# A change to a kernel

A Trainium2 kernel in Tile. Each change is traced through the code before it is run; then its result is given, and at the end why.

## The inputs

From the reference program:

~~~python
D_MODEL = 2048
BATCH = 1
SEQ = 256
DEPTH = 1
CHUNK = 64
D_MIX = D_MODEL
A_WIDTH = D_MIX // 4
A_HEAD_DIM = 128
A_HEADS = A_WIDTH // A_HEAD_DIM
A_BLOCK = 128
B_WIDTH = D_MIX // 4
POOL_WINDOWS = (2, 4, 8, 16)
POOL_GROUPS = len(POOL_WINDOWS)
B_GROUP = B_WIDTH // POOL_GROUPS
C_WIDTH = D_MIX - A_WIDTH - B_WIDTH
C_HEAD_DIM = 128
C_HEADS = C_WIDTH // C_HEAD_DIM
Q_BLOCK = 128
N_IN = 2 * A_WIDTH + B_WIDTH + 3 * C_WIDTH + C_HEADS
SPLITS = (A_WIDTH, 2 * A_WIDTH, 2 * A_WIDTH + B_WIDTH,
          2 * A_WIDTH + B_WIDTH + C_WIDTH, 2 * A_WIDTH + B_WIDTH + 2 * C_WIDTH,
          2 * A_WIDTH + B_WIDTH + 3 * C_WIDTH)
N_EXPERTS = 16
N_GROUPS = 4
EXPERTS_PER_GROUP = N_EXPERTS // N_GROUPS
TOPK_GROUP = 1
TOP_K = 2
D_EXPERT = D_MODEL // 2
MOE_BLOCK = 128
EPS = 1e-6
kernel_name = 'hybrid_gmlp_pool_fox_moe_encoder'
_drawn_inputs = setup_inputs
def setup_inputs(seed: int = 0) -> dict:
    key = jax.random.key(seed)
    ks = jax.random.split(key, 24)
    f32 = jnp.float32
    L, D = DEPTH, D_MODEL
    def nrm(k, shape, scale):
        return jax.random.normal(k, shape, f32) * scale
    return {
        'x': nrm(ks[0], (BATCH, SEQ, D), 1.0),
        'c': nrm(ks[1], (BATCH, D), 1.0),
        'w_ada': nrm(ks[2], (L, D, 6 * D), 0.5 * D ** -0.5),
        'b_ada': nrm(ks[3], (L, 6 * D), 0.02),
        'g_mix': 1.0 + nrm(ks[4], (L, D), 0.02),
        'g_ffn': 1.0 + nrm(ks[5], (L, D), 0.02),
        'w_in': nrm(ks[6], (L, D, N_IN), D ** -0.5),
        'a_ws': nrm(ks[7], (L, A_HEADS, A_BLOCK, A_BLOCK), 0.5 * A_BLOCK ** -0.5),
        'a_bs': 1.0 + nrm(ks[8], (L, A_HEADS, A_BLOCK), 0.02),
        'a_vg': 1.0 + nrm(ks[9], (L, A_HEADS, A_HEAD_DIM), 0.02),
        'b_w': nrm(ks[10], (L, POOL_GROUPS, B_GROUP, B_GROUP), B_GROUP ** -0.5),
        'b_scale': 1.0 + nrm(ks[11], (L, B_WIDTH), 0.02),
        'c_qg': 1.0 + nrm(ks[12], (L, C_HEAD_DIM), 0.02),
        'c_kg': 1.0 + nrm(ks[13], (L, C_HEAD_DIM), 0.02),
        'c_bf': jnp.linspace(0.0, 5.0, C_HEADS, dtype=f32)[None, :] + nrm(ks[14], (L, C_HEADS), 0.1),
        'w_out': nrm(ks[15], (L, D_MIX, D), D_MIX ** -0.5),
        'w_router': nrm(ks[16], (D, N_EXPERTS), D ** -0.5),
        'b_router': nrm(ks[17], (N_EXPERTS,), 0.01),
        'e_gate': nrm(ks[18], (L, N_EXPERTS, D, D_EXPERT), D ** -0.5),
        'e_up': nrm(ks[19], (L, N_EXPERTS, D, D_EXPERT), D ** -0.5),
        'e_down': nrm(ks[20], (L, N_EXPERTS, D_EXPERT, D), D_EXPERT ** -0.5),
    }
def setup_inputs(seed=0):
    import zlib
    import numpy as np
    out = dict(_drawn_inputs(seed))
    spreads = {}
    factors = {'g_mix': 7.895,
     'a_bs': 22.892,
     'a_vg': 48.471,
     'b_scale': 16.396,
     'c_qg': 64.0,
     'c_kg': 16.547,
     'g_ffn': 8.0,
     'b_router': 8.0}
    for name, (base, spread) in spreads.items():
        noise = np.random.default_rng([zlib.crc32(name.encode()), seed]).standard_normal(out[name].shape)
        drawn = base * np.exp(spread * noise) if base else spread * noise
        out[name] = __import__('jax').numpy.asarray(drawn.astype(out[name].dtype))
    for name, factor in factors.items():
        out[name] = (out[name] * factor).astype(out[name].dtype)
    return out
~~~

## The kernel

This version passes the check below. Parts that the changes do not touch are left out, as marked.

~~~python
from collections import deque
from contextlib import ExitStack
import numpy as np
import concourse.bass as bass
import concourse.bacc as bacc
import concourse.tile as tile
from concourse import mybir
from concourse.bass import ds
from concourse.bass_utils import run_bass_kernel_spmd
F32 = mybir.dt.float32
F32R = mybir.dt.float32r
I32 = mybir.dt.int32
PSUM = bass.MemoryType.PSUM
AF = mybir.ActivationFunctionType
OP = mybir.AluOpType
AX = mybir.AxisListType
SP = mybir.EngineType.SP
DVE = mybir.EngineType.DVE
T, D, FE, NE = 256, 2048, 1024, 16
KD = D // 128
N_IN = 4616
EPS = 1e-6
BIG = 4096.0
NEG = -1e30
ZU, ZV, ZP, ZQ, ZK, ZA, NZ = 0, 512, 1024, 1536, 2560, 3584, 4608
PRM = {}
_o = 0
for _n, _w in (("c", 16), ("bcol", 64), ("gmix", 16), ("gffn", 16), ("wfz", 128), ("bs", 4), ("bscale", 4), ("qg", 1),
               ("kg", 1), ("bf", 8), ("br", 16),
               ("wr", 256), ("vg", 512), ("wsT", 512), ("bw", 512)):
    PRM[_n] = (_o, _w)
    _o += _w
NPRM = _o
PRM_SMALL = PRM["wr"][0]
CAPS = [128] * 3 + [64] * 6 + [32] * 6 + [0]
ORDER = [9, 0, 3, 10, 1, 4, 11, 2, 5, 12, 6, 7, 13, 8, 14]
RING = 6
LOOK = 2
LOOK_ALL = 2
RING_MORE = 3
RING_LAST = 3
CHUNKS = [(0, 2), (2, 2), (4, 4), (8, 4), (12, 4)]
PLAN = [["n", "n", "n", "n0", "1h"], ["nn", "nn", "nn", "nn0", "1h"]] + \
    [["n", "n", "nm", "nn", "n", "n", "n0", "m", "1h"]] * 2
LAST = ["mwm", "mwm", "mwm", "mwam", "amwam", "mmwamm", "ammamm", "ammamgmx", "ammvamm", "ammsammpammtmm"]
G2 = [0, 1, 1, 1]
G2_LAST = (0, 0)
NG2 = 4
GAB = 2
RINGW = 2048
WSPLIT, WSO = "GGGGG", "G"
G1_AHEAD = 0
NORM = "GG"
M1A, M1B, M2A, M2B, G1 = "PPVV", "PPPP", "PPPP", "PPPP", "PVVV"
def body(tc, x_d, prm_d, bg_d, wada_d, win_d, wout_d, eg_d, eu_d, ed_d, out_d):
    nc = tc.nc
    root = ExitStack()
    root.enter_context(tc.manual_schedule())
    def pool(name, bufs=1, side=None, space=None):
        s = ExitStack()
        kw = {} if space is None else {"space": space}
        p = s.enter_context(tc.tile_pool(name=name, bufs=bufs, side=side, **kw))
        return p, s
    cst, s_cst = pool("cst")
    ringp, s_ring = pool("ring")
    small, s_small = pool("small", 2)
    ring_tiles = deque(ringp.tile([128, RINGW], F32, name=f"ring{i}") for i in range(RING))
    def ring():
        ring_tiles.rotate(-1)
        return ring_tiles[-1]
    todo = deque()
    def run_first():
        f, x, _ = todo.popleft()
        f(x) if x is not None else f()
    def step(prep, run, split=False):
        todo.append((run, prep(), split))
        while sum(p for _, _, p in todo) > LOOK or sum(x is not None for _, x, _ in todo) > LOOK_ALL:
            run_first()
    def then(f):
        todo.append((f, None, False)) if todo else f()
    def flush():
        while todo:
            run_first()
    V, S, G, E = nc.vector, nc.scalar, nc.gpsimd, nc.tensor
    def mm(out, lhsT, rhs, start=True, stop=True):
        E.matmul(out, lhsT=lhsT, rhs=rhs, start=start, stop=stop, skip_group_check=True)
    def split(hi, lo, src, eng=None):
        S.copy(hi, src)
        (eng or V).tensor_tensor(lo, src, hi.bitcast(F32), op=OP.subtract)
    def mm3(P, xh, xl, wh, wl, start, stop):
        mm(P, xh, wh, start, False)
        mm(P, xl, wh, False, False)
        mm(P, xh, wl, False, stop)
    c1, s_c1 = pool("c1", 1, side="right")
    prm1 = cst.tile([128, PRM_SMALL], F32, name="prm1")
    nc.scalar.dma_start(prm1, prm_d[:, :PRM_SMALL])
    prm2 = c1.tile([128, NPRM - PRM_SMALL], F32, name="prm2")
    def par(n):
        o, w = PRM[n]
        return prm1[:, o:o + w] if o < PRM_SMALL else prm2[:, o - PRM_SMALL:o - PRM_SMALL + w]
    xa = cst.tile([128, 2, D], F32, name="xa")
    for h in range(2):
        nc.sync.dma_start(xa[:, h, :], x_d[128 * h:128 * h + 128, :])
    jp = c1.tile([128, 256], F32, name="jp")
    G.iota(jp, pattern=[[1, 256]], base=0, channel_multiplier=-1, allow_small_or_imprecise_dtypes=True)
    ident = cst.tile([128, 128], F32, name="ident")
    V.tensor_scalar(ident, jp[:, :128], 0.0, None, op0=OP.is_equal)
    tri = c1.tile([128, 256], F32, name="tri")
    V.tensor_scalar(tri, jp, 0.0, None, op0=OP.is_ge)
    stri = c1.tile([128, 128], F32, name="stri")
    V.tensor_scalar(stri, jp[:, :128], 0.0, None, op0=OP.is_gt)
    ones = c1.tile([128, 128], F32, name="ones")
    V.memset(ones, 1.0)
    sel = cst.tile([128, 128], F32, name="sel")
    V.memset(sel, 0.0)
    for j in range(4):
        V.memset(sel[32 * j:32 * j + 1, :], 1.0)
    sel8 = c1.tile([128, 8], F32, name="sel8")
    V.tensor_copy(sel8, ident[:, 0:8])
    for j in range(1, 4):
        V.tensor_tensor(sel8, sel8, ident[:, 32 * j:32 * j + 8], op=OP.add)
    maskb = c1.tile([128, 256], F32, name="maskb")
    V.memset(maskb[:, :128], 0.0)
    V.tensor_scalar(maskb[:, 128:], jp[:, :128], 0.0, NEG, op0=OP.is_gt, op1=OP.mult)
    psA, s_psA = pool("psA", 1, space=PSUM)
    psM, s_psM = pool("psM", 3, space=PSUM)
    psT, s_psT = pool("psT", 1, space=PSUM)
    accs = [psA.tile([128, 512], F32, name=f"ada{i}") for i in range(2)]
    for a in accs:
        V.memset(a, 0.0)
    lgp = psA.tile([128, 512], F32, name="lgp")
# ... lines 132 to 134 left out
    def pm():
        return psM.tile([128, 512], F32, name="pm")
    tbanks = deque(psT.tile([128, 512], F32, name=f"pt{i}") for i in range(2))
    def pt():
        tbanks.rotate(-1)
        return tbanks[-1]
    bgt = cst.tile([8, 512], F32, name="bgt")
    nc.scalar.dma_start(bgt, bg_d.rearrange("a (q n) -> (a q) n", n=512))
    cact = cst.tile([128, KD], F32, name="cact")
    S.activation(cact, par("c"), AF.Silu)
    def ada_load(sec, k0, nk, g):
        n = 128 * nk
        r = RINGW // n
        w = ring().rearrange("p (k n) -> p k n", n=n)
        nc.sync.dma_start(w, wada_d[128 * r * g:128 * r * (g + 1), sec * D + 128 * k0:sec * D + 128 * k0 + n]
                          .rearrange("(k p) n -> p k n", p=128))
        return w
    def ada_parts(sec, k0, nk, after, acc, bias=None):
        P = accs[acc]
        r = 16 // nk
        ng = KD // r
        def one(g):
            def prep():
                return ada_load(sec, k0, nk, g)
            def run(w):
                for j in range(r):
                    k, t = r * g + j, j % 4
                    mm(P[32 * t:32 * t + 1, :128 * nk], cact[:, k:k + 1], w[:, j, :], start=k < 4,
                       stop=k >= KD - 4 and (t > 0 or bias is None))
                if g == ng - 1 and bias is not None:
                    mm(P[0:1, :], ident[0:8, bias:bias + 1], bgt, start=False)
                if g == ng - 1:
                    after(P)
            return prep, run
        return [one(g) for g in range(ng)]
    def sum_parts(sec, k0, nk, after, eng, tile_of, bias=None):
# ... lines 171 to 173 left out
        def one(g):
            def prep():
                w = ada_load(sec, k0, nk, g)
                if g == 0:
                    buf.append(tile_of()[:, :128 * nk])
                return w
            def run(w):
# ... lines 181 to 188 left out
                if g == ng - 1:
                    if bias is not None:
                        eng.scalar_tensor_tensor(a[0:8, :], bgt, ident[0:8, bias:bias + 1], a[0:8, :],
                                                 op0=OP.mult, op1=OP.add)
                    after(a)
            return prep, run
        return [one(g) for g in range(ng)]
    def steps(parts):
        return [lambda p=p: step(*p) for p in parts]
    def rows(P, nk):
        r4 = wk.tile([128, 512], F32, name="r4")[:, :128 * nk]
        S.copy(r4, P[:, :128 * nk])
        return r4
    def cols(r4, s, nk):
        p = pt()
        for m in range(nk):
            mm(p[:, m:m + 1], r4[:, 128 * m:128 * m + 128], s[:, 0:1])
        return p
    mod = cst.tile([128, 4, KD], F32, name="mod")
    bcol = par("bcol").rearrange("p (a k) -> p a k", a=4)
    def shift(i, k0, nk, p):
        s = slice(k0, k0 + nk)
        V.tensor_tensor(mod[:, i, s], p[:, 0:nk], bcol[:, i, s], op=OP.add)
    def scale(i, k0, nk, p, gain):
        s = slice(k0, k0 + nk)
        V.tensor_tensor(mod[:, i, s], p[:, 0:nk], bcol[:, i, s], op=OP.add)
        V.scalar_tensor_tensor(mod[:, i, s], mod[:, i, s], 1.0, par(gain)[:, s], op0=OP.add, op1=OP.mult)
    def rsqrt(out, ss, n, shape, name):
        v = small.tile(shape, F32, name=name + "v")
        t = small.tile(shape, F32, name=name + "t")
        V.tensor_scalar(v, ss, 1.0 / n, EPS, op0=OP.mult, op1=OP.add)
        S.activation(out, v, AF.Ln)
        S.activation(out, out, AF.Exp, scale=-0.5)
        V.tensor_tensor(t, out, out, op=OP.mult)
        V.tensor_tensor(t, t, v, op=OP.mult)
        V.tensor_scalar(t, t, -0.5, 1.5, op0=OP.mult, op1=OP.add)
        V.tensor_tensor(out, out, t, op=OP.mult)
    pb, s_pb = pool("pb", 1, side="right")
    hTs = [pb.tile([128, 2, 4, T], F32R, name=f"hT{i}") for i in range(2)]
    ylo = pb.tile([128, KD, T], F32R, name="ylo")
    def yhi(k):
        return hTs[0][:, (k - 8) // 4, k % 4, :] if k >= 8 else hTs[1][:, k // 4, k % 4, :]
    hp, s_hp = pool("hp", LOOK + 1, side="right")
    pa, s_pa = pool("pa")
    z = pa.tile([128, 2, NZ], F32, name="z")
    band0 = pa.tile([128, 4, 256], F32, name="band0")
    band1 = pa.tile([128, 4, 128], F32, name="band1")
    wk, s_wk = pool("wk", 2)
    ssx = cst.tile([128, 2], F32, name="ssx")
    for h in range(2):
        S.activation(hTs[h].rearrange("p a k t -> p (a k t)"), xa[:, h, :], AF.Square, accum_out=ssx[:, h:h + 1])
    rsx = cst.tile([128, 2], F32, name="rsx")
    rsqrt(rsx, ssx, D, [128, 2], "rx")
    diag = pa.tile([128, 2, 128], F32, name="diag")
    for h in range(2):
        V.tensor_scalar(diag[:, h, :], ident, rsx[:, h:h + 1], None, op0=OP.mult)
    def band(g):
        w = (2, 4, 8, 16)[g]
        rc = wk.tile([128, T], F32, name="hf")
        G.iota(rc, pattern=[[1, 256]], base=1, channel_multiplier=0, allow_small_or_imprecise_dtypes=True)
        V.tensor_scalar(rc, rc, float(w), None, op0=OP.min)
        V.reciprocal(rc, rc)
        V.scalar_tensor_tensor(rc, jp, float(w), rc, op0=OP.is_lt, op1=OP.mult)
        G.tensor_tensor(band0[:, g, :], rc, tri, op=OP.mult)
        G.tensor_tensor(band0[:, g, :128], band0[:, g, :128], ident, op=OP.subtract)
        rc = wk.tile([128, T], F32, name="hf")
        V.tensor_scalar(rc[:, :128], jp[:, :128], float(w), 1.0 / w, op0=OP.is_lt, op1=OP.mult)
        G.tensor_tensor(band1[:, g, :], rc[:, :128], tri[:, :128], op=OP.mult)
        G.tensor_tensor(band1[:, g, :], band1[:, g, :], ident, op=OP.subtract)
    wfz = par("wfz").rearrange("p (k e) -> p k e", e=8)
    def hbuf(q):
        return hTs[(len(CHUNKS) - q) % 2]
    def make_h(q):
# ... lines 262 to 264 left out
        for c in range(nk):
            k = k0 + c
            p = pt()
            for h in range(2):
                mm(p[:, 128 * h:128 * h + 128], xa[:, h, 128 * k:128 * k + 128], diag[:, h, :])
            t = wk.tile([128, T], F32, name="hf")
            V.tensor_scalar(t, p[:, :T], mod[:, 1, k:k + 1], mod[:, 0, k:k + 1], op0=OP.mult, op1=OP.add)
            split(hq[:, 0, c, :], hq[:, 1, c, :], t)
            if late is not None:
                late()
            def late(k=k, t=t):
                o = 32 * (k % 4)
                mm(fzp[o:o + 8, :], wfz[:, k, :], t, start=k < 4, stop=k >= KD - 4)
        todo.insert(1, (late, None, False)) if todo else late()
    PIECES = ["q1", "k1", "va1", "q2", "k2", "va2", "v", "u", "p"]
    PCOL = {"va2": ZA + 512, "q1": ZQ, "k1": ZK, "va1": ZA, "q2": ZQ + 512, "k2": ZK + 512,
            "v": ZV, "u": ZU, "p": ZP}
    SMALL = [(ZQ, 1024), (ZK, 1024), (ZA, 1024), (ZU, 1024), (ZP, 512)]
    def halves(src, engs, xs, banks, first, last, after):
        buf = []
        def one(a):
            def prep():
                if a == 0:
                    w = ring().rearrange("p (k n) -> p k n", k=4)
                    nc.sync.dma_start(w, src.rearrange("(k p) n -> p k n", p=128))
                    buf.append(w)
                hl = hp.tile([128, 2, 2, 512], F32R, name="whl")
                split(hl[:, 0], hl[:, 1], buf[0][:, 2 * a:2 * a + 2, :], engs[a])
                return hl
            def run(hl):
                P = banks()
                for h in range(2):
                    for c in range(2):
                        xh, xl = xs(2 * a + c, h)
                        mm3(P[h], xh, xl, hl[:, 0, c, :], hl[:, 1, c, :], first and a + c == 0, last and a + c == 2)
                if a == 1:
                    after(P)
# ... lines 302 to 304 left out
    def put(q, c0, P):
        for h in range(2):
            dst = z[:, h, c0:c0 + 512]
            if q == 0:
                S.copy(dst, P[h])
            else:
                V.tensor_tensor(dst, dst, P[h], op=OP.add)
    def hpart(q, c, h):
        hq, s = hbuf(q), slice(128 * h, 128 * h + 128)
        return hq[:, 0, c, s], hq[:, 1, c, s]
    WS = [{"V": V, "G": G}[c] for c in WSPLIT]
    def piece(q, name):
        c0 = PCOL[name]
        k0 = 128 * CHUNKS[q][0]
        P = []
        def banks():
            if not P:
                P.extend([pm(), pm()])
            return P
        halves(win_d[k0:k0 + 512, c0:c0 + 512], (V, WS[q]), lambda c, h: hpart(q, c, h), banks, True, True,
               lambda P: put(q, c0, P))
    def small_piece(q, c0, n):
        k0 = 128 * CHUNKS[q][0]
        buf = []
        def one(a):
            def prep():
                if a == 0:
                    w = ring()[:, :2 * n].rearrange("p (k n) -> p k n", k=2)
                    nc.sync.dma_start(w, win_d[k0:k0 + 256, c0:c0 + n].rearrange("(k p) n -> p k n", p=128))
                    buf.append(w)
                hl = hp.tile([128, 2, 2, 512], F32R, name="whl")
                split(hl[:, 0], hl[:, 1], buf[0][:, :, 512 * a:512 * a + 512], (V, WS[q])[a])
                return hl
            def run(hl):
                P = [pm(), pm()]
                for h in range(2):
                    for c in range(2):
                        mm3(P[h], *hpart(q, c, h), hl[:, 0, c, :], hl[:, 1, c, :], c == 0, c == 1)
                put(q, c0 + 512 * a, P)
            step(prep, run, True)
        for a in range(n // 512):
            one(a)
    hold = {}
    def col_mod(sec, i, chunk, gain=None, eng=None):
        k0, nk = chunk
        def fin(r, s):
            p = cols(r, s, nk)
            shift(i, k0, nk, p) if gain is None else scale(i, k0, nk, p, gain)
        def after(P):
            r4 = rows(P, nk)
            hold[i] = lambda: fin(r4, sel)
        def after_sum(a):
            hold[i] = lambda: fin(a, ones)
        if eng is None:
            return steps(ada_parts(sec, k0, nk, after, 0 if sec < 2 else 1))
        return steps(sum_parts(sec, k0, nk, after_sum, eng, lambda: wk.tile([128, 512], F32, name="ga", bufs=GAB)))
    for f in col_mod(0, 0, CHUNKS[0]) + col_mod(1, 1, CHUNKS[0], "gmix"):
        f()
    flush()
    hold[0]()
    hold[1]()
    make_h(0)
    nlf = pa.tile([128, 2, 8], F32, name="nlf")
    Fq = pa.tile([128, 2, 8], F32, name="Fq")
    fst = {}
    def forget_a():
        fs = wk.tile([128, 256], F32, name="hf")
        V.tensor_copy(fs, fzp)
        zf = pt()
        for h in range(2):
            mm(zf[:, 8 * h:8 * h + 8], fs[:, 128 * h:128 * h + 128], sel8)
        a = wk.tile([128, 2, 8], F32, name="fa")
        b = wk.tile([128, 2, 8], F32, name="fb")
# ... lines 378 to 381 left out
        S.activation(b, b, AF.Exp)
        S.activation(b, b, AF.Ln, bias=1.0)
        V.tensor_scalar(a, a, -1.0, 0.0, op0=OP.mult, op1=OP.max)
        V.tensor_tensor(nlf, a, b, op=OP.add)
    def forget_b():
        p = pt()
        mm(p[:, 0:8], tri[:, :128], nlf[:, 0, :])
        mm(p[:, 8:16], tri[:, :128], nlf[:, 1, :], stop=False)
        mm(p[:, 8:16], ones, nlf[:, 0, :], start=False)
        V.tensor_scalar(Fq, p[:, :16].rearrange("p (h e) -> p h e", h=2), -1.0, None, op0=OP.mult)
    sqj = wk.tile([128, 128], F32, name="sqj", bufs=1)
    sst = {}
    def squares(key, i, n, c0):
        if key not in sst:
            sst[key] = wk.tile([128, n, 2, 4], F32, name="ss" + key, bufs=1)
        for h in range(2):
            for e in range(4):
                S.activation(sqj, z[:, h, c0 + 128 * e:c0 + 128 * e + 128], AF.Square,
                             accum_out=sst[key][:, i, h, e:e + 1])
    def roots(key):
        ss = sst[key]
        r = wk.tile(list(ss.shape), F32, name="hr" + key, bufs=1)
        rsqrt(r, ss, 128, list(ss.shape), "hr" + key)
        sst[key] = r
    def norm(key, i, c0, engs):
        for h in range(2):
            v = z[:, h, c0:c0 + 512].rearrange("p (e d) -> p e d", e=4)
            engs[h].tensor_tensor(v, v, sst[key][:, i, h, :, None].to_broadcast([128, 4, 128]), op=OP.mult)
    NE_QK = tuple({"V": V, "G": G}[c] for c in NORM)
    qgs = pa.tile([128, 1], F32, name="qgs")
    V.tensor_scalar(qgs, par("qg"), 128.0 ** -0.5, None, op0=OP.mult)
    QK, SS, PT = {}, {}, {}
    def att_a(hd):
        p = pt()
        for i, c0 in enumerate((ZQ, ZK)):
            for h in range(2):
                E.transpose(p[:, 256 * i + 128 * h:256 * i + 128 * h + 128],
                            z[:, h, c0 + 128 * hd:c0 + 128 * hd + 128], ident)
        qk = wk.tile([128, 512], F32, name="qk")
        S.activation(qk[:, :256], p[:, :256], AF.Identity, scale=qgs)
        V.tensor_scalar(qk[:, 256:], p[:, 256:], par("kg"), None, op0=OP.mult)
        QK[hd] = qk
    def att_b(hd):
        qk = QK.pop(hd)
        p = pt()
        lb = [nlf[:, h, hd:hd + 1].to_broadcast([128, 128]) for h in range(2)]
        mm(p[:, 0:128], qk[:, 0:128], qk[:, 256:384], stop=False)
        mm(p[:, 0:128], lb[0], tri[:, :128], start=False)
        mm(p[:, 128:384], qk[:, 128:256], qk[:, 256:512], stop=False)
        mm(p[:, 128:384], lb[0], tri, start=False, stop=False)
        mm(p[:, 256:384], lb[1], tri[:, :128], start=False)
        s = wk.tile([128, 384], F32, name="s")
        V.scalar_tensor_tensor(s[:, :128], p[:, :128], Fq[:, 0, hd:hd + 1], maskb[:, 128:], op0=OP.add, op1=OP.add)
        V.scalar_tensor_tensor(s[:, 128:], p[:, 128:384], Fq[:, 1, hd:hd + 1], maskb, op0=OP.add, op1=OP.add)
        nm = wk.tile([128, 4], F32, name="nm")
        V.tensor_reduce(nm[:, 0:1], s[:, :128], AX.X, OP.max, negate=True)
        V.tensor_reduce(nm[:, 1:2], s[:, 128:], AX.X, OP.max, negate=True)
        S.activation(s[:, :128], s[:, :128], AF.Exp, bias=nm[:, 0:1], accum_out=nm[:, 2:3])
        S.activation(s[:, 128:], s[:, 128:], AF.Exp, bias=nm[:, 1:2], accum_out=nm[:, 3:4])
# ... lines 441 to 444 left out
    def att_c(hd):
        s = SS.pop(hd)
        p = pt()
        for i in range(3):
            E.transpose(p[:, 128 * i:128 * i + 128], s[:, 128 * i:128 * i + 128], ident)
        t = wk.tile([128, 384], F32, name="ptr")
        S.copy(t, p[:, :384])
        PT[hd] = t
    def att_d(hd):
        t = PT.pop(hd)
        c0 = ZA + 128 * hd
        p = pt()
        mm(p[:, :256], z[:, 0, c0:c0 + 128], t[:, :256], stop=False)
        mm(p[:, 128:256], z[:, 1, c0:c0 + 128], t[:, 256:], start=False)
        split(yhi(8 + hd), ylo[:, 8 + hd, :], p[:, :256])
    def att_step(i):
        for f, d in ((att_a, 0), (att_b, 1), (att_c, 2), (att_d, 3)):
            if 0 <= i - d < 8:
                f(i - d)
    wsT = par("wsT").rearrange("p (h t) -> p h t", h=4)
    def gm_gelu():
        G.memset(wsT[64:128, :, 0:64], 0.0)
        for c0 in (ZV, ZU):
            for h in range(2):
                S.activation(z[:, h, c0:c0 + 512], z[:, h, c0:c0 + 512], AF.Gelu_apprx_tanh)
    def gm_v():
        roots("v")
        norm("v", 0, ZV, (V, G))
        vg = par("vg").rearrange("p (e d) -> p e d", e=4)
        for h in range(2):
            v = z[:, h, ZV:ZV + 512].rearrange("p (e d) -> p e d", e=4)
            (V, G)[h].tensor_tensor(v, v, vg, op=OP.mult)
    def gm_sp():
        bs = par("bs")
        for e in range(4):
            p = pm()
            mm(p[:, :256], wsT[:, e, :], z[:, :, ZV + 128 * e:ZV + 128 * e + 128])
            u = z[:, :, ZU + 128 * e:ZU + 128 * e + 128]
            V.scalar_tensor_tensor(u, p[:, :256].rearrange("p (h d) -> p h d", h=2), bs[:, e:e + 1], u,
                                   op0=OP.add, op1=OP.mult)
    def gm_t():
        for e in range(4):
            p = pm()
            for h in range(2):
                E.transpose(p[:, 128 * h:128 * h + 128], z[:, h, ZU + 128 * e:ZU + 128 * e + 128], ident)
            split(yhi(e), ylo[:, e, :], p[:, :256])
    bw = par("bw").rearrange("p (g e) -> p g e", g=4)
    def pool_mix():
        bsc = par("bscale")
        ds_ = []
        for g in range(5):
            if g < 4:
                c0 = ZP + 128 * g
                p = pm()
                mm(p[:, :256], z[:, 0, c0:c0 + 128], band0[:, g, :], stop=False)
                mm(p[:, 128:256], z[:, 1, c0:c0 + 128], band1[:, g, :], start=False)
                d = wk.tile([128, 256], F32, name="hf")
                V.tensor_copy(d, p[:, :256])
# ... lines 503 to 510 left out
    def ENG(c):
        return {"P": None, "V": V, "G": G}[c]
# ... lines 513 to 520 left out
    def mods(n):
        for _ in range(min(n, len(mod2))):
            f, c = mod2.popleft()
            if c is not None:
                f0 = hold_next(c)
                f()
                then(f0)
            else:
                f()
    def hold_next(c):
        return lambda: hold[c]()
    last = len(CHUNKS) - 1
    for q in range(last):
# ... lines 534 to 536 left out
        for i in range(len(SMALL if half else PIECES)):
            if half:
                small_piece(q, *SMALL[i])
            else:
                piece(q, PIECES[i])
            if q == 0 and i < 4:
                then(lambda i=i: band(i))
            for c in PLAN[q][i]:
                if c == "m":
                    mods(1)
                elif c == "n":
                    nxt.popleft()()
                elif c == "h":
                    then(lambda q=q: make_h(q + 1))
                else:
                    then(lambda c=int(c): hold[c]())
        if q == 0:
            nc.scalar.dma_start(prm2, prm_d[:, PRM_SMALL:])
# ... lines 555 to 565 left out
    def att(n):
        for _ in range(min(n, len(steps_a))):
            then(lambda i=steps_a.popleft(): att_step(i))
    for i, order in enumerate(LAST):
        if i < len(PIECES):
            piece(last, PIECES[i])
        for c in order:
            if c == "a":
                att(1)
            elif c == "m":
                mods(1)
            elif c == "w":
                for f in work.get(PIECES[i], ()):
                    then(f)
            else:
                then(named[c])
    att(11)
    mods(len(mod2))
    flush()
    while tbanks[-1] is not accs[0]:
        tbanks.rotate(-1)
    tbanks.pop()
    V.memset(accs[0], 0.0)
    s_wk.close()
    s_pa.close()
    ring2, s_ring2 = pool("ring2")
    ring_tiles.extend(ring2.tile([128, RINGW], F32, name=f"ringm{i}") for i in range(RING_MORE))
    wk2, s_wk2 = pool("wk2", 2)
    ss1 = cst.tile([128, 2, 4], F32, name="ss1")
    def gate_args(sec, q, out):
        return sec, 4 * q, 4, lambda P: S.copy(out, P), q % 2, 4 * (sec // 3) + q
    wr = par("wr").rearrange("p (k e) -> p k e", e=16)
    wra = wk2.tile([128, KD, 16], F32, name="wra", bufs=1)
    V.tensor_tensor(wra, wr, mod[:, 3, :, None].to_broadcast([128, KD, 16]), op=OP.mult)
    lconst = wk2.tile([128, 16], F32, name="lconst", bufs=1)
    def logit_const():
        p = pt()
        for k in range(KD):
            mm(p[0:1, :16], mod[:, 2, k:k + 1], wr[:, k, :], start=k == 0, stop=k == KD - 1)
        S.copy(lconst[0:1, :], p[0:1, :16])
        p = pt()
        mm(p[:, :16], ones[0:1, :], lconst[0:1, :])
        S.copy(lconst, p[:, :16])
    mm(lgp.rearrange("p h e -> p (h e)"), maskb[:, :128], ident[:, :32], stop=False)
    rt, s_rt = pool("rt")
    def rtile(shape, name):
        return rt.tile(shape, F32, name=name)
    io512 = rtile([128, 512], "io512")
    G.iota(io512, pattern=[[1, 512]], base=0, channel_multiplier=0, allow_small_or_imprecise_dtypes=True)
    iow = {}
    for w in (128, 64, 32):
        iow[w] = cst.tile([128, 128], F32, name=f"iow{w}")
        G.iota(iow[w], pattern=[[0, 128 // w], [1, w]], base=0, channel_multiplier=0,
               allow_small_or_imprecise_dtypes=True)
    ioR = rtile([128, 16, 16], "ioR")
    G.iota(ioR, pattern=[[1, 16], [0, 16]], base=0, channel_multiplier=0, allow_small_or_imprecise_dtypes=True)
    ioE = rtile([128, 16, 16], "ioE")
    G.iota(ioE, pattern=[[0, 16], [1, 16]], base=0, channel_multiplier=0, allow_small_or_imprecise_dtypes=True)
    rev = rtile([128, 16], "rev")
    G.iota(rev, pattern=[[-1, 16]], base=16, channel_multiplier=0, allow_small_or_imprecise_dtypes=True)
    triE = rtile([128, 16, 16], "triE")
    V.tensor_tensor(triE, ioE, ioR, op=OP.is_lt)
    capR = rtile([128, 16], "capR")
    o = 0
    for w in (128, 64, 32, 0):
        n = CAPS.count(w)
        V.memset(capR[:, o:o + n], float(w))
        o += n
    limR = rtile([128, 16], "limR")
    V.tensor_scalar(limR, capR, -1.0, 512.0, op0=OP.mult, op1=OP.add)
    WO = (V, {"V": V, "G": G}[WSO])
    def wout_steps(n, Ps):
        def banks():
            if not Ps:
                Ps.extend([pm(), pm()])
            return Ps
        def one(g):
            def xs(c, h):
                k, s = 4 * g + c, slice(128 * h, 128 * h + 128)
                return yhi(k)[:, s], ylo[:, k, s]
            return lambda: halves(wout_d[512 * g:512 * g + 512, 512 * n:512 * n + 512], WO, xs, banks,
                                  g == 0, g == 3, lambda P: None)
        return [one(g) for g in range(4)]
    def x1_block(n, Ps, g1):
        for h in range(2):
            t = wk2.tile([128, 512], F32, name="xg")
            V.tensor_tensor(t, Ps[h], g1, op=OP.mult)
            xs = xa[:, h, 512 * n:512 * n + 512]
            (V if h else G).tensor_tensor(xs, xs, t, op=OP.add)
            S.activation(t, xs, AF.Square, accum_out=ss1[:, h, n:n + 1])
    x1T = {}
    def logit_a(n):
        x1T[n] = []
        for a in range(2):
            p = pt()
            for c in range(2):
                for h in range(2):
                    k = 4 * n + 2 * a + c
                    E.transpose(p[:, 256 * c + 128 * h:256 * c + 128 * h + 128], xa[:, h, 128 * k:128 * k + 128], ident)
            t = wk2.tile([128, 512], F32, name="x1T", bufs=2)
            if a:
                S.copy(t, p)
            else:
                V.tensor_copy(t, p)
            x1T[n].append(t)
    def logit_b(n):
        for a in range(2):
            for c in range(2):
                for h in range(2):
                    k = 4 * n + 2 * a + c
                    mm(lgp[:, h, :], x1T[n][a][:, 256 * c + 128 * h:256 * c + 128 * h + 128], wra[:, k, :],
                       start=False, stop=k == KD - 1)
    def g1_bc(n):
        p = pt()
        mm(p, sel if n == 0 or G1[n] == "P" else ones, r4s[n])
        g1 = wk2.tile([128, 512], F32, name="g1")
        S.copy(g1, p)
        return g1
    def grow():
        return wk2.tile([128, 512], F32, name="grow", bufs=2)
    def grow2():
        return wk2.tile([128, 512], F32, name="grow2", bufs=4)
    def g1_steps(n):
        r4s.append(grow())
        if n == 0:
            S.copy(r4s[0], g1_first[0])
            return []
        if G1[n] == "P":
            return steps(ada_parts(*gate_args(2, n, r4s[n])))
        return steps(sum_parts(2, 4 * n, 4, lambda a: None, ENG(G1[n]), lambda: r4s[n], n))
    r4s = []
    g1q = deque()
    def g1_load(n):
        for _ in range(n):
            while not g1q and len(r4s) < 4:
                g1q.extend(g1_steps(len(r4s)))
            if g1q:
                g1q.popleft()()
    g1_load(G1_AHEAD)
    r2, g2p, g1s = [], deque(), {}
    def g2_run(n):
        for _ in range(min(n, len(g2p))):
            step(*g2p.popleft())
    for n in range(4):
        Ps = []
        ws = wout_steps(n, Ps)
        for g in range(4):
            ws[g]()
            g1_load(1)
            if n == 3 and g == 0:
                r2 += [grow2() for _ in range(4)]
                for q in range(4):
                    g2p.extend(ada_parts(*gate_args(5, q, r2[q])))
            if n == 3:
                for _ in range(G2[g]):
                    step(*g2p.popleft())
            if n == 0 and g == 3:
                then(logit_const)
            if g == 1 and n > 0:
                then(lambda n=n: logit_a(n - 1))
            if g == 2:
                then(lambda n=n: g1s.__setitem__(n, g1_bc(n)))
                if n > 0:
                    then(lambda n=n: logit_b(n - 1))
        then(lambda n=n, Ps=Ps: x1_block(n, Ps, g1s[n]))
    g2_run(G2_LAST[0])
    flush()
    logit_a(3)
    g2_run(G2_LAST[1])
    flush()
    logit_b(3)
    ssum = cst.tile([128, 2], F32, name="ssum")
    V.tensor_reduce(ssum, ss1, AX.X, OP.add)
    rs1 = cst.tile([128, 2], F32, name="rs1")
    rsqrt(rs1, ssum, D, [128, 2], "r1")
    B3 = [128, 2, 16]
    sc = rtile(B3, "sc")
    for h in range(2):
        V.scalar_tensor_tensor(sc[:, h, :], lgp[:, h, :], rs1[:, h:h + 1], lconst, op0=OP.mult, op1=OP.add)
    S.activation(sc, sc, AF.Exp, scale=-1.0)
    V.tensor_scalar(sc, sc, 1.0, None, op0=OP.add)
    V.reciprocal(sc, sc)
    sl = rtile(B3, "sl")
    V.tensor_tensor(sl, sc, par("br")[:, None, :].to_broadcast(B3), op=OP.add)
    s4 = sl.rearrange("p h (g e) -> p (h g) e", g=4)
    p6 = rtile([128, 8, 6], "p6")
    V.tensor_tensor(p6[:, :, 0:3], s4[:, :, 0:3], s4[:, :, 1:4], op=OP.add)
    V.tensor_tensor(p6[:, :, 3:5], s4[:, :, 0:2], s4[:, :, 2:4], op=OP.add)
    V.tensor_tensor(p6[:, :, 5:6], s4[:, :, 0:1], s4[:, :, 3:4], op=OP.add)
    gs = rtile([128, 2, 4], "gs")
    V.tensor_reduce(gs.rearrange("p h g -> p (h g)"), p6, AX.X, OP.max)
    m1 = rtile([128, 2], "m1")
    def first_max(val, n, name):
        oh = rtile([128, 2, n], name)
        V.tensor_reduce(m1, val, AX.X, OP.max)
        V.tensor_tensor(oh, val, m1[:, :, None].to_broadcast([128, 2, n]), op=OP.is_ge)
        V.tensor_tensor(oh, oh, rev[:, None, :n].to_broadcast([128, 2, n]), op=OP.mult)
        V.tensor_reduce(m1, oh, AX.X, OP.max)
        V.tensor_tensor(oh, oh, m1[:, :, None].to_broadcast([128, 2, n]), op=OP.is_equal)
        return oh
    gm = first_max(gs, 4, "gm")
    gmx = gm.rearrange("p h g -> p (h g)")[:, :, None].to_broadcast([128, 8, 4])
    V.tensor_tensor(s4, s4, gmx, op=OP.mult)
    V.tensor_scalar(gm, gm, -1.0, -NEG, op0=OP.add, op1=OP.mult)
    V.tensor_tensor(s4, s4, gmx, op=OP.add)
    oh1 = first_max(sl, 16, "oh1")
    V.scalar_tensor_tensor(sl, oh1, 2 * NEG, sl, op0=OP.mult, op1=OP.add)
    oh2 = first_max(sl, 16, "oh2")
    M = rtile(B3, "M")
    V.tensor_tensor(M, oh1, oh2, op=OP.add)
    g2_run(len(g2p) - NG2)
    pp = pt()
    mm(pp[:, 0:16], stri, M[:, 0, :])
    mm(pp[:, 16:32], stri, M[:, 1, :], stop=False)
    mm(pp[:, 16:32], ones, M[:, 0, :], start=False)
    mm(pp[:, 32:48], ones, M[:, 0, :], stop=False)
    mm(pp[:, 32:48], ones, M[:, 1, :], start=False)
    g2_run(16)
    flush()
    pos = rtile([128, 3, 16], "pos")
    V.tensor_copy(pos, pp[:, :48].rearrange("p (a e) -> p a e", a=3))
    cnt = pos[:, 2, :]
    SQ = [128, 16, 16]
    tmp = rtile(SQ, "tmp")
    def rowb(v):
        return v[:, None, :].to_broadcast(SQ)
    def colb(v):
        return v[:, :, None].to_broadcast(SQ)
    def pick(out, mat, row):
        V.tensor_tensor(tmp, mat, rowb(row), op=OP.mult)
        V.tensor_reduce(out, tmp, AX.X, OP.add)
    key = rtile([128, 16], "key")
    V.scalar_tensor_tensor(key, cnt, 16.0, rev, op0=OP.mult, op1=OP.add)
    rank = rtile([128, 16], "rank")
    V.tensor_tensor(tmp, rowb(key), colb(key), op=OP.is_gt)
    V.tensor_reduce(rank, tmp, AX.X, OP.add)
    ohR = rtile(SQ, "ohR")
    V.tensor_tensor(ohR, ioR, rowb(rank), op=OP.is_equal)
    order = rtile([128, 16], "order")
    pick(order, ohR, ioE[:, 0, :])
    irow = cst.tile([1, 128], I32, name="irow")
    V.tensor_copy(irow[:, 0:16], order[0:1, :])
    start = rtile([128, 16], "start")
    V.tensor_tensor(tmp, rowb(key), colb(key), op=OP.is_lt)
    pick(start, tmp, cnt)
    s_hp.close()
    s_pb.close()
    s_c1.close()
    pg2, s_pg2 = pool("pg2", 1, side="right")
    g2w = {w: pg2.tile([128, 2048 * w // 128], F32, name=f"g2w{w}") for w in (128, 64, 32)}
    ring_tiles.extend(pg2.tile([128, RINGW], F32, name=f"ringl{i}") for i in range(RING_LAST))
    XT = pg2.tile([128, KD, 512], F32, name="XT")
    oneh = pg2.tile([128, 2, 512], F32, name="oneh")
    sl1 = rtile(B3, "sl1")
    sl2 = rtile([128, 2, 2], "sl2")
    V.tensor_tensor(sl1, pos[:, 0:2, :], start[:, None, :].to_broadcast(B3), op=OP.add)
    t3 = rtile(B3, "t3")
    for i, oh in enumerate((oh1, oh2)):
        V.tensor_tensor(t3, sl1, oh, op=OP.mult)
        V.tensor_reduce(sl2[:, i, :], t3, AX.X, OP.add)
    oht = rtile([128, 512], "oht")
    for h in range(2):
        V.tensor_scalar(oneh[:, h, :], io512, sl2[:, 0, h:h + 1], rs1[:, h:h + 1], op0=OP.is_equal, op1=OP.mult)
        V.tensor_scalar(oht, io512, sl2[:, 1, h:h + 1], rs1[:, h:h + 1], op0=OP.is_equal, op1=OP.mult)
        V.tensor_tensor(oneh[:, h, :], oneh[:, h, :], oht, op=OP.add)
    def gather(half, k, bank):
        o = slice(256 * half, 256 * half + 256)
        p = bank()
        for h in range(2):
            mm(p[:, :256], xa[:, h, 128 * k:128 * k + 128], oneh[:, h, o], start=h == 0, stop=h == 1)
        if k % 2 or half == 0:
            S.activation(XT[:, k, o], p[:, :256], AF.Identity, scale=mod[:, 3, k:k + 1], bias=mod[:, 2, k:k + 1])
        else:
            V.tensor_scalar(XT[:, k, o], p[:, :256], mod[:, 3, k:k + 1], mod[:, 2, k:k + 1], op0=OP.mult, op1=OP.add)
    staR = rtile([128, 16], "staR")
    stc = rtile([128, 16], "stc")
    pick(staR, ohR, start)
    V.tensor_tensor(stc, staR, limR, op=OP.min)
    V.tensor_copy(irow[:, 32:48], stc[0:1, :])
    for k in range(KD):
        gather(0, k, pm)
    cntR = rtile([128, 16], "cntR")
    pick(cntR, ohR, cnt)
    gate = rtile(B3, "gate")
    V.tensor_tensor(gate, sc, M, op=OP.mult)
    den = rtile([128, 2], "den")
    V.tensor_reduce(den, gate, AX.X, OP.add)
    V.reciprocal(den, den)
    V.tensor_tensor(gate, gate, den[:, :, None].to_broadcast(B3), op=OP.mult)
    posR = cst.tile([128, 2, 16], F32, name="posR")
    gatR = cst.tile([128, 2, 16], F32, name="gatR")
    posO = cst.tile([128, 2, 16], F32, name="posO")
    gatO = cst.tile([128, 2, 16], F32, name="gatO")
    dlt = rtile([128, 16], "dlt")
    V.tensor_tensor(dlt, staR, stc, op=OP.subtract)
    V.tensor_scalar(t3, M, -BIG, BIG, op0=OP.mult, op1=OP.add)
    V.tensor_tensor(t3, t3, pos[:, 0:2, :], op=OP.add)
    for h in range(2):
        pick(posR[:, h, :], ohR, t3[:, h, :])
        pick(gatR[:, h, :], ohR, gate[:, h, :])
    ovf = rtile([128, 16], "ovf")
    V.tensor_tensor(ovf, cntR, capR, op=OP.is_gt)
    ovi = rtile([128, 16], "ovi")
    pick(ovi, triE, ovf)
    nov = rtile([128, 1], "nov")
    V.tensor_reduce(nov, ovf, AX.X, OP.add)
    V.tensor_copy(irow[:, 48:49], nov[0:1, :])
    ohO = rtile(SQ, "ohO")
    V.tensor_tensor(ohO, ioR, rowb(ovi), op=OP.is_equal)
    V.tensor_tensor(ohO, ohO, rowb(ovf), op=OP.mult)
    ov = rtile([128, 16], "ov")
    pick(ov, ohO, order)
    V.tensor_copy(irow[:, 64:80], ov[0:1, :])
    st2 = rtile([128, 16], "st2")
    st2c = rtile([128, 16], "st2c")
    V.tensor_tensor(st2, staR, capR, op=OP.add)
    V.tensor_scalar(st2c, st2, 384.0, None, op0=OP.min)
    pick(ov, ohO, st2c)
    V.tensor_copy(irow[:, 80:96], ov[0:1, :])
    V.tensor_tensor(st2, st2, st2c, op=OP.subtract)
    V.tensor_tensor(st2, st2, capR, op=OP.subtract)
    for h in range(2):
        V.tensor_tensor(ov, posR[:, h, :], capR, op=OP.is_lt)
        V.scalar_tensor_tensor(ov, ov, BIG, posR[:, h, :], op0=OP.mult, op1=OP.add)
        V.tensor_tensor(ov, ov, st2, op=OP.add)
        pick(posO[:, h, :], ohO, ov)
        pick(gatO[:, h, :], ohO, gatR[:, h, :])
        V.tensor_tensor(posR[:, h, :], posR[:, h, :], dlt, op=OP.add)
    for w in (128, 64, 32):
# ... lines 895 to 908 left out
    def bank():
        return psB.tile([128, 512], F32, name="bank")
    def lbank():
        return psL.tile([128, 512], F32, name="lbank")
    fill = deque()
    mo, s_mo = pool("mo", 2)
    def onehot_T(w, pos_of, gate_of):
        g = mo.tile([128, 2, 128], F32, name="oh")
        p = bank()
        for h in range(2):
            V.tensor_scalar(g[:, h, :], iow[w], pos_of(h), gate_of(h), op0=OP.is_equal, op1=OP.mult)
            E.transpose(p[:, 128 * h:128 * h + 128], g[:, h, :], ident)
        gt = mo.tile([128, 256], F32, name="gt")
        S.copy(gt, p[:, :256])
        return gt
    def up_stage(w, xr, load):
        nt = 128 // w
        fb = FE // nt
        P = [lbank() for _ in range(max(2, 2 * fb // 512))]
# ... lines 928 to 951 left out
        hid = mo.tile([128, FE], F32, name="hid", bufs=1)
# ... lines 953 to 961 left out
    def hid_T(w, hid):
        nc_ = 8 * w // 128
        hT2 = mo.tile([128, 8, 128], F32, name="hidT", bufs=1)
        for b in range((nc_ + 3) // 4):
            p = bank()
            n = min(4, nc_)
            for c in range(n):
                E.transpose(p[:, 128 * c:128 * c + 128], hid[:, 512 * b + 128 * c:512 * b + 128 * c + 128], ident)
            V.tensor_copy(hT2[:, 4 * b:4 * b + n, :], p[:, :128 * n].rearrange("p (c s) -> p c s", c=n))
        def lhs(kk):
            js, c = divmod(kk, nc_)
            return hT2[:, c, w * js:w * js + w]
        return lhs
    def down_stage(w, hid, load):
# ... lines 976 to 979 left out
        P = [lbank() for _ in range(nb)]
# ... lines 981 to 988 left out
        y = mo.tile([128, D], F32, name="y", bufs=1)
# ... lines 990 to 992 left out
    def scatter(w, y, gt, done=None):
# ... lines 994 to 996 left out
        def one(h, b, j):
            p = bank()
            mm(p, gt[w * j:w * j + w, 128 * h:128 * h + 128], y[w * j:w * j + w, 512 * b:512 * b + 512])
            c0 = db * j + 512 * b
            a = xa[:, h, c0:c0 + 512]
            V.tensor_tensor(a, a, p, op=OP.add)
            if done is not None:
                done(h, c0)
        return [lambda h=h, b=b, j=j: one(h, b, j) for h in range(2) for b in range(nb) for j in range(nt)]
    def store(h, c0):
        nc.scalar.dma_start(out_d[128 * h:128 * h + 128, c0:c0 + 512], xa[:, h, c0:c0 + 512])
    def down_last(w, hid, gt, load):
# ... lines 1009 to 1011 left out
        for b in range(4):
            P = lbank()
# ... lines 1014 to 1021 left out
            y = mo.tile([128, 512], F32, name="yl")
            V.tensor_tensor(y, P, g2w[128][:, c0:c0 + 512], op=OP.mult)
            if late is not None:
                late()
            def late(y=y, c0=c0):
                for h in range(2):
                    p = bank()
                    mm(p, gt[:, 128 * h:128 * h + 128], y)
                    a = xa[:, h, c0:c0 + 512]
                    V.tensor_tensor(a, a, p, op=OP.add)
                    store(h, c0)
        late()
    def make_load(e):
        def load(v, src, r0, nr, c0=0, ncol=None):
            ncol = src.shape[2] if ncol is None else ncol
            nc.sync.dma_start(v, src[ds(e, 1), r0:r0 + nr, c0:c0 + ncol].rearrange("a (k p) n -> p (a k) n", p=128))
        return load
    def reg(i, engines, hi, why):
        return nc.values_load(irow[0:1, i:i + 1], engines=engines, min_val=0, max_val=hi,
                              skip_runtime_bounds_check_because=why)
    why = "computed on the chip within these bounds"
    pend = None
    def tokens(r):
        w = CAPS[r]
        s0 = reg(32 + r, [DVE], 512 - w, why)
        xr = mo.tile([128, KD, 128], F32, name="xr", bufs=1)
        for a in range(4):
            V.tensor_copy(xr[:, 4 * a:4 * a + 4, :w], XT[:, 4 * a:4 * a + 4, ds(s0, w)])
        return xr
    xr = tokens(ORDER[0])
    for i, r in enumerate(ORDER):
        w = CAPS[r]
        load = make_load(reg(r, [SP], NE - 1, why))
        gts = []
        if pend is not None:
            fill.extend(scatter(*pend))
        elif i == 0:
            fill.extend(lambda k=k: (gather(1, k, bank), gather(1, k + 1, bank)) for k in range(0, KD, 2))
        fill.insert(1, lambda: gts.append(onehot_T(w, lambda h: posR[:, h, r:r + 1], lambda h: gatR[:, h, r:r + 1])))
# ... lines 1061 to 1070 left out
    with tc.For_i(0, n_ov, 1) as i, ExitStack() as inner:
        mo = inner.enter_context(tc.tile_pool(name="mo2", bufs=1))
        psL = inner.enter_context(tc.tile_pool(name="psL2", bufs=6, space=PSUM))
        psB = inner.enter_context(tc.tile_pool(name="psB2", bufs=2, space=PSUM))
# ... lines 1075 to 1078 left out
        pg = mo.tile([128, 4], F32, name="pg")
# ... lines 1080 to 1083 left out
        xr = mo.tile([128, KD, 128], F32, name="xr")
# ... lines 1085 to 1093 left out
def kernel(**inputs):
    a = {n: np.asarray(v) for n, v in inputs.items()}
    def col(v, n):
        return v.reshape(n, 128).T
    def bc(v):
        return np.broadcast_to(v.reshape(1, -1), (128, v.size))
# ... lines 1100 to 1122 left out
    args = [nc.dram_tensor(n, v.shape, mybir.dt.from_np(v.dtype), kind="ExternalInput").ap()
            for n, v in arrays.items()]
    args.append(nc.dram_tensor("out_0_dram", (T, D), F32, kind="ExternalOutput").ap())
# ... lines 1126 to 1130 left out
~~~

## The check

Each version is built for the chip and then run in the instruction-level simulator with its race detector on. The run must end, and the outputs must be finite and agree with the reference within bounds. A version can fail by a data race, a semaphore race, a deadlock, NaN or inf, wrong values, a read of memory that it has not written, or a refusal by the build. The simulator fills memory that was never written with NaN and refuses most reads of bytes that still belong to an earlier tile. Tile gives a tile its slot at its first write; tiles of one tag take their slots in the order in which the code first writes them, while other ready work may be reordered; a deadlock over slots is found when the kernel is built.

## Change 1, to the kernel above

~~~diff
--- before.py
+++ after.py
@@ -44,7 +44,6 @@
     [["n", "n", "nm", "nn", "n", "n", "n0", "m", "1h"]] * 2
 LAST = ["mwm", "mwm", "mwm", "mwam", "amwam", "mmwamm", "ammamm", "ammamgmx", "ammvamm", "ammsammpammtmm"]
 G2 = [0, 1, 1, 1]
-G2_LAST = (0, 0)
 NG2 = 4
 GAB = 2
 RINGW = 2048
@@ -592,6 +591,7 @@
     ring_tiles.extend(ring2.tile([128, RINGW], F32, name=f"ringm{i}") for i in range(RING_MORE))
     wk2, s_wk2 = pool("wk2", 2)
     ss1 = cst.tile([128, 2, 4], F32, name="ss1")
+    lnj = cst.tile([128, 1], F32, name="lnj")
     def gate_args(sec, q, out):
         return sec, 4 * q, 4, lambda P: S.copy(out, P), q % 2, 4 * (sec // 3) + q
     wr = par("wr").rearrange("p (k e) -> p k e", e=16)
@@ -623,6 +623,10 @@
     G.iota(ioE, pattern=[[0, 16], [1, 16]], base=0, channel_multiplier=0, allow_small_or_imprecise_dtypes=True)
     rev = rtile([128, 16], "rev")
     G.iota(rev, pattern=[[-1, 16]], base=16, channel_multiplier=0, allow_small_or_imprecise_dtypes=True)
+    ec = rtile([16, 1], "ec")
+    G.iota(ec, pattern=[[1, 1]], base=0, channel_multiplier=1, allow_small_or_imprecise_dtypes=True)
+    revc = rtile([16, 1], "revc")
+    V.tensor_scalar(revc, ec, -1.0, 16.0, op0=OP.mult, op1=OP.add)
     triE = rtile([128, 16, 16], "triE")
     V.tensor_tensor(triE, ioE, ioR, op=OP.is_lt)
     capR = rtile([128, 16], "capR")
@@ -653,8 +657,11 @@
             xs = xa[:, h, 512 * n:512 * n + 512]
             (V if h else G).tensor_tensor(xs, xs, t, op=OP.add)
             S.activation(t, xs, AF.Square, accum_out=ss1[:, h, n:n + 1])
+    def root_x1():
+        V.tensor_reduce(ssum, ss1, AX.X, OP.add)
+        rsqrt(rs1, ssum, D, [128, 2], "r1")
     x1T = {}
-    def logit_a(n):
+    def logit_a(n, between=None):
         x1T[n] = []
         for a in range(2):
             p = pt()
@@ -663,7 +670,10 @@
                     k = 4 * n + 2 * a + c
                     E.transpose(p[:, 256 * c + 128 * h:256 * c + 128 * h + 128], xa[:, h, 128 * k:128 * k + 128], ident)
             t = wk2.tile([128, 512], F32, name="x1T", bufs=2)
-            if a:
+            if a and between is not None:
+                between()
+                V.tensor_copy(t, p)
+            elif a:
                 S.copy(t, p)
             else:
                 V.tensor_copy(t, p)
@@ -721,6 +731,8 @@
                     step(*g2p.popleft())
             if n == 0 and g == 3:
                 then(logit_const)
+            if n == 3 and g == 2:
+                then(lambda: S.activation(lnj, ident[:, 0:1], AF.Ln))
             if g == 1 and n > 0:
                 then(lambda n=n: logit_a(n - 1))
             if g == 2:
@@ -728,16 +740,11 @@
                 if n > 0:
                     then(lambda n=n: logit_b(n - 1))
         then(lambda n=n, Ps=Ps: x1_block(n, Ps, g1s[n]))
-    g2_run(G2_LAST[0])
     flush()
-    logit_a(3)
-    g2_run(G2_LAST[1])
-    flush()
+    ssum = cst.tile([128, 2], F32, name="ssum")
+    rs1 = cst.tile([128, 2], F32, name="rs1")
+    logit_a(3, root_x1)
     logit_b(3)
-    ssum = cst.tile([128, 2], F32, name="ssum")
-    V.tensor_reduce(ssum, ss1, AX.X, OP.add)
-    rs1 = cst.tile([128, 2], F32, name="rs1")
-    rsqrt(rs1, ssum, D, [128, 2], "r1")
     B3 = [128, 2, 16]
     sc = rtile(B3, "sc")
     for h in range(2):
@@ -775,16 +782,13 @@
     V.tensor_tensor(M, oh1, oh2, op=OP.add)
     g2_run(len(g2p) - NG2)
     pp = pt()
+    for h in range(2):
+        mm(pp[:, 32:48], ones, M[:, h, :], h == 0, h == 1)
+    for h in range(2):
+        mm(pp[0:16, 48:49], M[:, h, :], ones[:, 0:1], h == 0, h == 1)
     mm(pp[:, 0:16], stri, M[:, 0, :])
     mm(pp[:, 16:32], stri, M[:, 1, :], stop=False)
     mm(pp[:, 16:32], ones, M[:, 0, :], start=False)
-    mm(pp[:, 32:48], ones, M[:, 0, :], stop=False)
-    mm(pp[:, 32:48], ones, M[:, 1, :], start=False)
-    g2_run(16)
-    flush()
-    pos = rtile([128, 3, 16], "pos")
-    V.tensor_copy(pos, pp[:, :48].rearrange("p (a e) -> p a e", a=3))
-    cnt = pos[:, 2, :]
     SQ = [128, 16, 16]
     tmp = rtile(SQ, "tmp")
     def rowb(v):
@@ -795,16 +799,30 @@
         V.tensor_tensor(tmp, mat, rowb(row), op=OP.mult)
         V.tensor_reduce(out, tmp, AX.X, OP.add)
     key = rtile([128, 16], "key")
-    V.scalar_tensor_tensor(key, cnt, 16.0, rev, op0=OP.mult, op1=OP.add)
+    keyc = rtile([16, 1], "keyc")
+    V.scalar_tensor_tensor(key, pp[:, 32:48], 16.0, rev, op0=OP.mult, op1=OP.add)
+    V.scalar_tensor_tensor(keyc, pp[0:16, 48:49], 16.0, revc, op0=OP.mult, op1=OP.add)
+    rkc = rtile([16, 17], "rkc")
+    V.tensor_scalar(rkc[:, 0:16], key[0:16, :], keyc, None, op0=OP.is_gt)
+    V.tensor_reduce(rkc[:, 16:17], rkc[:, 0:16], AX.X, OP.add)
+    ohc = rtile([16, 16], "ohc")
+    V.tensor_scalar(ohc, ioE[0:16, 0, :], rkc[:, 16:17], None, op0=OP.is_equal)
+    po = pt()
+    mm(po[:, 0:16], ec.to_broadcast([16, 128]), ohc)
+    g2_run(16)
+    flush()
+    irow = cst.tile([1, 128], I32, name="irow")
+    V.tensor_copy(irow[:, 0:16], po[0:1, 0:16])
+    order = rtile([128, 16], "order")
+    V.tensor_copy(order, po[:, 0:16])
+    pos = rtile([128, 3, 16], "pos")
+    V.tensor_copy(pos, pp[:, :48].rearrange("p (a e) -> p a e", a=3))
+    cnt = pos[:, 2, :]
     rank = rtile([128, 16], "rank")
     V.tensor_tensor(tmp, rowb(key), colb(key), op=OP.is_gt)
     V.tensor_reduce(rank, tmp, AX.X, OP.add)
     ohR = rtile(SQ, "ohR")
     V.tensor_tensor(ohR, ioR, rowb(rank), op=OP.is_equal)
-    order = rtile([128, 16], "order")
-    pick(order, ohR, ioE[:, 0, :])
-    irow = cst.tile([1, 128], I32, name="irow")
-    V.tensor_copy(irow[:, 0:16], order[0:1, :])
     start = rtile([128, 16], "start")
     V.tensor_tensor(tmp, rowb(key), colb(key), op=OP.is_lt)
     pick(start, tmp, cnt)
~~~

### Trace

1. The diff, hunk by hunk.
 - `G2_LAST` is removed; it was `(0, 0)`.
 - New `lnj`, cst, [128,1].
 - New `ec`, `revc`, rt, [16,1].
 - New `root_x1` wraps the reduce of `ss1` and `rsqrt(rs1, ...)`.
 - `logit_a` takes `between`; with it, the a=1 evacuation moves from S to V.
 - At n=3, g=2 an `AF.Ln` activation of `ident[:, 0:1]` into `lnj` is queued.
 - The tail keeps one flush, and `ssum`/`rs1` are allocated before `logit_a(3, root_x1)`.
 - The count matmuls move to the front of bank `pp`, and column 48 on partitions 0..15 is added.
 - `key` reads PSUM; `keyc`, `rkc`, `ohc` and a second bank `po` yield `order`; `irow`, `order` and `pos` are written after the flush.

2. `G2_LAST`. Both calls were `g2_run(0)`, which gives `range(0)` and adds no step. After the first `flush()` the queue `todo` is empty. `logit_a` adds nothing to it, so the second flush had nothing to run. No remaining printed line names `G2_LAST`. Closed.

3. `root_x1`. Are `ssum` and `rs1` bound at the call? They are locals of `body`, assigned on the two lines before `logit_a(3, root_x1)`, and the closure is first called there. Is `ss1` complete? Columns n=0..3 and h=0,1 come from `accum_out=ss1[:, h, n:n + 1]` in `x1_block`. The n=3 call is queued by `then` and run by `flush()`. All 8 columns precede the reduce, and Tile adds the S-to-V wait. Closed.

4. `logit_a(3)`. For a=0, `p=pt()` takes four transposes and V copies it to an x1T tile. For a=1, the next bank takes four transposes, then `between()` runs its V and S work, which touches no PSUM, and V copies `p`. Tag x1T has bufs=2. The tiles of n=2 were last read by `logit_b(2)`, queued at n=3, g=2 and flushed. Both slots can be released. `logit_b(3)` then reads the two new tiles. Closed.

5. `S.activation(lnj, ident[:, 0:1], AF.Ln)`. Are all inputs in the domain of Ln? `jp` has base 0, pattern step 1 and channel multiplier -1, so jp[p,0] = -p. `V.tensor_scalar(ident, jp[:, :128], 0.0, None, op0=OP.is_equal)` gives ident[0,0] = 1 and ident[p,0] = 0 for p = 1..127. No scale or bias is passed, so x' = 0 on 127 partitions. Ln(1) = 0 on partition 0, while Ln(0) is minus infinity on the others. The Trainium skill (ScalarE: Activation LUTs) says that a zero input gets the function's own special constant; it does not print Ln's. Mathematically that constant is -inf.

6. Does a later line neutralise it? `lnj` is read nowhere, so the infinity cannot spread to `out_d`. The instruction still produces it: n=3, g=2 occurs once on every run, and the following `flush()` guarantees that the queued function runs. The other Ln calls differ: `rsqrt` feeds a mean square plus EPS, and `forget_a` adds `bias=1.0` to an exponential. The printed masks use NEG = -1e30 and so stay finite. The suspicion therefore stands: a non-finite value arises on the way. The outcome depends on whether an unread infinite result is checked.

7. Bank `pp`. Does one start bit spoil another group? Columns 32:48 run h=0 start=True, h=1 start=False, and complete. Column 48 on partitions 0..15 does the same: its start clears bits of quadrant 0, but no open group is there. Columns 0:16 are a single matmul. Columns 16:32 use start, then accumulate, with no start between. The Trainium skill (PSUM) says that a start clears bits, not data, so finished sums survive. `M[:, h, :]` as lhsT [128,16] against `ones[:, 0:1]` gives a [16,1] output, the count of expert e on partition e. Closed.

8. `key` and `keyc`. Each has one PSUM input and one SBUF input (`rev`, `revc`), which is legal for V. `ec` has pattern [[1,1]] and channel multiplier 1, so ec[e] = e and revc[e] = 16 - e. This matches rev[e] = 16 - e. Hence keyc[e] = 16*cnt[e] + 16 - e = key[e], exact in fp32. V reads `pp` only after Tile has ordered it behind the matmuls.

9. Rank. rkc[e,j] = key[j] > key[e] over 16 columns, summed into column 16, is the old rank. Input columns 0:16 and output column 16:17 do not overlap. `ioE[0:16, 0, :]` has pattern [[0,16],[1,16]], hence 0..15, so ohc[e,r] = (r == rank[e]). For e=0 the self comparison is 0; for e=15 the columns j<15 are also covered. The keys are distinct, because `rev` breaks ties, so each column r has one 1.

10. `po`. K=16, M=128, N=16: po[m,r] = sum of e*ohc[e,r] = order[r] on every partition. The broadcast lhsT is the same form as `lb` in `att_b`. All operands start at partition 0. `pt()` rotates away from `pp`; at least the two `pt` banks remain after the pop. `g2_run(16)` goes through `ada_parts`, partly left out; its printed matmuls write `accs`, and its `after` here is an S.copy of P. `pos` still finds columns 0:48 of `pp`, all written.

11. Later readers. `irow[:, 0:16]` is written before `reg(r, ...)`; `order` before `pick(ov, ohO, order)`; `cnt` before `pick(start, tmp, cnt)`. `stri` and `ones` are last read before `s_c1.close()`. The space growth is a few small tiles, and the total cannot be formed.

12. Weighing. The routing rewrite is algebraically equal to the old one, and its PSUM groups are sound. The one certain irregularity is the logarithm of zero on 127 partitions, on every schedule and before routing. The forecast is an inf on the way, met at the `lnj` activation. The doubt is that nothing reads `lnj`, so a check of outputs alone would let the version through.

Verdict before the run: it produces NaN or inf (chance of passing: 32 in 100).

### Result

The version produced NaN or inf.

~~~text
NonfiniteError: dt.float32@ident_83_set:[[128, 128], [1, 1]]_acted has 127 nonfinite elements, 99.21875%
~~~

## Trying a fix

Steps 5 and 6 found this fault. The message's operand is ident, [128, 128] read as one column, and its 127 nonfinite elements are the zeros of partitions 1 to 127. The early Ln needs a positive input on every partition and no other reader; the tile ones holds 1.0 everywhere.

~~~diff
--- before.py
+++ after.py
@@ -733,5 +733,5 @@
                 then(logit_const)
             if n == 3 and g == 2:
-                then(lambda: S.activation(lnj, ident[:, 0:1], AF.Ln))
+                then(lambda: S.activation(lnj, ones[:, 0:1], AF.Ln))
             if g == 1 and n > 0:
                 then(lambda n=n: logit_a(n - 1))
~~~

The tile ones is set to 1.0 before any use and its pool c1 closes only after the routing matmuls, so Ln gives 0 on all 128 partitions. No space is added and the early Ln keeps its place. What remains is a second fault hidden behind this stop, in the po bank, the small tiles of partitions 0 to 15 or the left-out lines; the trace found these sound, so passing is likely. Chance of passing: 88 in 100.

The patched version passed the check.

The run confirms that with `ones[:, 0:1]` the early logarithm and the rest of change 1 pass together; the patched version was not run on a chip. This cures the fault: the infinity is no longer made, and no overlap or part of the change is given up. No printed line shows another such place.

Three phrases of the try are false. "no other reader": `ones` is also read by matmuls such as `mm(pp[:, 32:48], ones, M[:, h, :], h == 0, h == 1)`, and harmlessly, since reads may share it. "are the zeros": the nonfinite elements are the logarithms of those zeros. "the trace found these sound": it could not judge the left-out lines, and step 11 left the total of the space open; the passing run speaks for them.

## Why change 1 failed

The rule comes from the message: the simulator objects to a non-finite activation result even if nothing reads it. Before the change, the printed logarithms had arguments kept above zero: `rsqrt` adds `EPS` to a mean square, and `forget_a` passes `bias=1.0` over an exponential.

On a chip only the checker's objection remains: no printed line reads `lnj`, and the ScalarE page describes a zero input as one of a function's special results, with no fault. Chip behaviour was not run.

The trace in hindsight. The forecast was right, and by the true cause. Step 5 decided it, and step 6 added that the result is unread yet always produced. The result settles the doubt left in steps 6 and 12: an unread infinite activation result is checked. The special result of Ln at zero was not printed and was taken from mathematics; the message confirms that it is non-finite. Step 10 is wrong to call `ada_parts` partly left out: it is printed whole, and the left-out lines nearby belong to `sum_parts`. Step 10 did lean on left-out lines for the banks in `tbanks`; the patched version, which keeps the routing rewrite, shows no failure there in the simulator. No second fault appeared.

To carry over. When a dummy activation is added, perhaps to load a table early, evaluate the function on every partition of its operand: a column of an identity is zero on all but one, so Ln of it is non-finite and the simulator stops even if the result is unread.
